# A change to a kernel

A Trainium2 kernel in raw Bass. Each change is traced through the code before it is run; then its result is given, and at the end why.

## The inputs

From the reference program:

~~~python
D_MODEL = 1024
BATCH = 1
SEQ = 1024
DEPTH = 1
D_MIX = D_MODEL
HEAD_DIM = 64
NSA_HEADS = 8
NSA_KV_HEADS = 2
NSA_GROUP = NSA_HEADS // NSA_KV_HEADS
D_NSA = NSA_HEADS * HEAD_DIM
D_KV = NSA_KV_HEADS * HEAD_DIM
D_CONV = D_MIX - D_NSA
CONV_GROUPS = D_CONV // HEAD_DIM
CONV_WIDTH = 3
N_BRANCH = 3
ROPE_THETA = 500000.0
ROT_DIM = HEAD_DIM // 4
CMP_LEN = 32
CMP_STRIDE = 16
CMP_HIDDEN = 2 * HEAD_DIM
SEL_BLOCK = 64
SEL_TOPK = 16
WINDOW = 512
Q_BLOCK = 64
EPS = 1e-6
NEG_INF = -1e30
FORCE_SCORE = 1e9
SPLIT_SIZES = (D_NSA, 6 * D_KV, N_BRANCH * NSA_HEADS, D_NSA, D_CONV, D_CONV, D_CONV, D_CONV)
D_IN = sum(SPLIT_SIZES)
SPLIT_POINTS = tuple(int(v) for v in np.cumsum(SPLIT_SIZES)[:-1])
kernel_name = "hybrid_nsa_shortconv_layer"
_drawn_inputs = setup_inputs
def setup_inputs(seed: int = 0) -> dict:
    key = jax.random.key(seed)
    ks = jax.random.split(key, 17)
    L = DEPTH
    def nrm(k, shape, scale):
        return jax.random.normal(k, shape, jnp.float32) * scale
    f_in = CMP_LEN * HEAD_DIM
    return {
        "x": nrm(ks[0], (BATCH, SEQ, D_MODEL), 1.0),
        "norm_w": 1.0 + nrm(ks[1], (L, D_MODEL), 0.01),
        "w_in": nrm(ks[2], (L, D_MODEL, D_IN), D_MODEL ** -0.5),
        "q_norm_w": 1.0 + nrm(ks[3], (L, HEAD_DIM), 0.01),
        "k_norm_w": 1.0 + nrm(ks[4], (L, N_BRANCH, HEAD_DIM), 0.01),
        "cmp_k_pos": nrm(ks[5], (L, CMP_LEN, HEAD_DIM), 0.02),
        "cmp_k_w1": nrm(ks[6], (L, f_in, CMP_HIDDEN), f_in ** -0.5),
        "cmp_k_b1": nrm(ks[7], (L, CMP_HIDDEN), 0.01),
        "cmp_k_w2": nrm(ks[8], (L, CMP_HIDDEN, HEAD_DIM), CMP_HIDDEN ** -0.5),
        "cmp_v_pos": nrm(ks[9], (L, CMP_LEN, HEAD_DIM), 0.02),
        "cmp_v_w1": nrm(ks[10], (L, f_in, CMP_HIDDEN), f_in ** -0.5),
        "cmp_v_b1": nrm(ks[11], (L, CMP_HIDDEN), 0.01),
        "cmp_v_w2": nrm(ks[12], (L, CMP_HIDDEN, HEAD_DIM), CMP_HIDDEN ** -0.5),
        "conv_w": nrm(ks[13], (L, CONV_WIDTH, D_CONV), CONV_WIDTH ** -0.5),
        "conv_b": nrm(ks[14], (L, D_CONV), 0.01),
        "w_out": nrm(ks[15], (L, D_MIX, D_MODEL), D_MIX ** -0.5),
    }
def setup_inputs(seed=0):
    import zlib
    import numpy as np
    out = dict(_drawn_inputs(seed))
    spreads = {}
    factors = {'norm_w': 6.551,
     'q_norm_w': 64.0,
     'k_norm_w': 64.0,
     'cmp_k_pos': 64.0,
     'cmp_k_b1': 64.0,
     'cmp_v_pos': 64.0,
     'cmp_v_b1': 200.0,
     'conv_b': 200.0,
     'cmp_k_w1': 7.113,
     'cmp_k_w2': 7.083,
     'cmp_v_w1': 6.85,
     'cmp_v_w2': 5.699}
    for name, (base, spread) in spreads.items():
        noise = np.random.default_rng([zlib.crc32(name.encode()), seed]).standard_normal(out[name].shape)
        drawn = base * np.exp(spread * noise) if base else spread * noise
        out[name] = __import__('jax').numpy.asarray(drawn.astype(out[name].dtype))
    for name, factor in factors.items():
        out[name] = (out[name] * factor).astype(out[name].dtype)
    return out
~~~

## The kernel

This version passes the check below. Parts that the changes do not touch are left out, as marked.

~~~python
from contextlib import ExitStack
import numpy as np
import concourse.bass as bass
from concourse import mybir
F32 = mybir.dt.float32
F32R = mybir.dt.float32r
BF16 = mybir.dt.bfloat16
U16 = mybir.dt.uint16
ALU = mybir.AluOpType
ACT = mybir.ActivationFunctionType
AX = mybir.AxisListType
P = 128
# ... lines 13 to 16 left out
HD = 64
# ... lines 18 to 148 left out
    for hf in range(2):
        assert step_of(16 * TILES.index(("cb", t, 2328 + P * t)) + 8 * hf + 7) >= c + 2 + 2 * hf
WOUT_STEP = step_of(OUT_0 - 9) + 1
LAST_STEPS = (output_step(2 * LAST) + 6, output_step(2 * LAST + 1))
def wout_at(k):
    return [j for j in range(2 * NK) if WOUT_STEP + j // 2 == k]
def wout_piece(j):
    n, k = divmod(j, NK)
    return KT_ORDER[k], slice(n * 512, (n + 1) * 512)
def transposes_until():
    tp, pt, at, pv = 1, 0, {}, {}
    for k in range(STEPS):
        n, t = turns_at(k)
        if n is not None:
            tp += len(t)
            pt += len(t)
            at[n], pv[n] = tp, pt
        if queries_at(k) is not None:
            tp += 1
    return at, pv
def hybrid_layer(nc: bass.Bass, x, xcm, wpack, wside, wout, normw, qnorm, knorm, par, const, maskc, out):
    with ExitStack() as ctx:
        def sb(name, shape, dt=F32, c=ctx):
            return c.enter_context(nc.sbuf_tensor(name, shape, dt))
        cst = sb("cst", [P, NC_])
        maskb = sb("maskb", [P, NB_], BF16)
        gate = sb("gate", [P, NT, 3 * HEADS])
        kend = sb("kend", [P, GROUPS, P + CB], F32R)
        vcmp = sb("vcmp", [P, GROUPS, P], F32R)
        nmax = sb("nmax", [P, 4, 2])
        psums = sb("psums", [P, 4, 2])
        precip = sb("precip", [P, 4, 2])
        prm = sb("prm", [P, NPAR])
        zeros = sb("zeros", [P, 512], BF16)
        nw = sb("nw", [P, NK])
        with ExitStack() as c:
            xlow = sb("xlow", [P, 4, SEQ], F32, c)
        kst = sb("kst", [P, 2, GROUPS, SEQ], F32R)
        val = sb("val", [P, 2, NT, GROUPS, P], F32R)
        mixn = sb("mixn", [P, 4, SEQ])
        with ExitStack() as c:
            xc = sb("xc", [P, 2, 16, P], F32R, c)
        mixc = sb("mixc", [P, 4, SEQ])
        qp = sb("qp", [P, 16 * 512])
        with ExitStack() as c:
            hh = sb("hh", [P, NK, SEQ], F32R, c)
            hl = sb("hl", [P, NK, SEQ], F32R, c)
        with ExitStack() as c:
            woh = sb("woh", [P, NK, DM], F32R, c)
            wol = sb("wol", [P, NK, DM], F32R, c)
            with ExitStack() as d:
                wh, wl = [None, None], [None, None]
                for s in (1, 0):
                    wh[s] = sb(f"wh{s}", [P, NK * (256 + 24 * s)], F32R, d)
                    wl[s] = sb(f"wl{s}", [P, NK * (256 + 24 * s)], F32R, d)
                sq = sb("sq", [P, 2, 512], F32, d)
                hnorm = sb("hnorm", [P, 4, HD], F32, d)
                w2h = sb("w2h", [P, 2, HD], F32R, d)
                w2l = sb("w2l", [P, 2, HD], F32R, d)
                stat = sb("stat", [P, 5, NSTAT], F32, d)
                qtmp = sb("qtmp", [P, 4 * 256], F32, d)
                hid = sb("hid", [P, 4, P], F32, d)
                ckr = sb("ckr", [P, 2, HD], F32, d)
                cksq = sb("cksq", [P, HD], F32, d)
                cktmp = sb("cktmp", [P, 4, ROT], F32, d)
                hbias = sb("hbias", [P, 2], F32, d)
            with ExitStack() as d:
                fh, fl = [None] * 3, [None] * 3
                for s in range(3):
                    fh[s] = sb(f"fh{s}", [P, 512], F32R, d)
                    fl[s] = sb(f"fl{s}", [P, 512], F32R, d)
                fraw = [sb(f"fraw{s}", [P, 512], F32, d) for s in range(2)]
            with ExitStack() as d:
                xo = [sb(f"xo{s}", [P, 512], F32, d) for s in range(2)]
                msh = sb("msh", [P, NK, P], F32R, d)
                msl = sb("msl", [P, NK, P], F32R, d)
                wor = [None, None] + [sb(f"wor{s}", [P, 512], F32, d) for s in (2, 3)]
                qd = sb("qd", [P, GH, 2, HD], F32, d)
                qh = sb("qh", [P, GH, P], F32R, d)
                ql = sb("ql", [P, GH, P], F32R, d)
                pth = [sb(f"pth{s}", [P, 512], F32R, d) for s in range(2)]
# ... lines 230 to 235 stand in the diff
                    wor[0], wor[1] = (sb(f"wor{s}", [P, 512], F32, f) for s in (0, 1))
        with ExitStack() as c:
            pj = [c.enter_context(nc.psum_tensor(f"pj{s}", [P, 512], F32)) for s in range(4)]
            xt = [c.enter_context(nc.psum_tensor(f"xt{s}", [P, 512], F32)) for s in range(4)]
        with ExitStack() as c:
            sc = [c.enter_context(nc.psum_tensor(f"sc{s}", [P, 1024], F32)) for s in range(2)]
            tp = [c.enter_context(nc.psum_tensor(f"tp{s}", [P, 512], F32)) for s in range(2)]
            po = c.enter_context(nc.psum_tensor("po", [P, 512], F32))
            pf = c.enter_context(nc.psum_tensor("pf", [P, 512], F32))
        def sem(name):
            return ctx.enter_context(nc.semaphore(name))
        const_in, param_in, normw_in = sem("const_in"), sem("param_in"), sem("normw_in")
        x_in = [sem(f"x_in{s}") for s in range(NK + 3)]
        raw_in = [sem(f"raw_in{s}") for s in range(4)]
        scratch_set, zeros_set = sem("scratch_set"), sem("zeros_set")
        masks_in, w2_hi, w2_ready = sem("masks_in"), sem("w2_hi"), sem("w2_ready")
        x_sq, sq_added, sums_turned = sem("x_sq"), sem("sq_added"), sem("sums_turned")
        x_sum, x_std, r_ready = sem("x_sum"), sem("x_std"), sem("r_ready")
        rb_ready, rb_turned = sem("rb_ready"), sem("rb_turned")
        hh_ready, hl_ready, q_low = sem("hh_ready"), sem("hl_ready"), sem("q_low")
        xs_ready, hs_ready, ls_ready = sem("xs_ready"), sem("hs_ready"), sem("ls_ready")
        q_sums = sem("q_sums")
        wh_ready, wl_ready = sem("wh_ready"), sem("wl_ready")
        item_done, act_rel, dve_rel = sem("item_done"), sem("act_rel"), sem("dve_rel")
        sq_ready, sq_read = sem("sq_ready"), sem("sq_read")
        head_std = sem("head_std")
        th_ready, q_normed = sem("th_ready"), sem("q_normed")
        blocks_ready, xch_ready, xcl_ready = sem("blocks_ready"), sem("xch_ready"), sem("xcl_ready")
        hid_done, hid_pre, hid_tanh, hid_act = sem("hid_done"), sem("hid_pre"), sem("hid_tanh"), sem("hid_act")
        hdh_ready, hdl_ready, cmp_done = sem("hdh_ready"), sem("hdl_ready"), sem("cmp_done")
        ck_raw, ck_std, cv_hi, cv_ready = sem("ck_raw"), sem("ck_std"), sem("cv_hi"), sem("cv_ready")
        ck_sum = sem("ck_sum")
        keys_normed, kt_done, kt_hi, kt_ready = sem("keys_normed"), sem("kt_done"), sem("kt_hi"), sem("kt_ready")
        gate_raw, gate_tanh = sem("gate_raw"), sem("gate_tanh")
        dve_chain, pool_chain = sem("dve_chain"), sem("pool_chain")
        fraw_in = [sem(f"fraw_in{s}") for s in range(2)]
        fh_ready, fl_ready, half_used = sem("fh_ready"), sem("fl_ready"), sem("half_used")
        f_done, f_tanh, cz_done = sem("f_done"), sem("f_tanh"), sem("cz_done")
        f_free = [sem(f"f_free{s}") for s in range(2)]
        conv_first, conv_done = sem("conv_first"), sem("conv_done")
        wor_in = [sem(f"wor_in{s}") for s in range(4)]
        woh_ready, wol_ready = sem("woh_ready"), sem("wol_ready")
        qd_ready, qh_ready, kend_ready = sem("qd_ready"), sem("qh_ready"), sem("kend_ready")
        s_done, max_ready, exp_done = sem("s_done"), sem("max_ready"), sem("exp_done")
        recip_ready, factor_ready = sem("recip_ready"), sem("factor_ready")
        p_act, p_dve, cmp_scaled = sem("p_act"), sem("p_dve"), sem("cmp_scaled")
        tp_done, tp_read, pth_ready = sem("tp_done"), sem("tp_read"), sem("pth_ready")
        pv_done, ot_copied, o_read, mix_ready = sem("pv_done"), sem("ot_copied"), sem("o_read"), sem("mix_ready")
        msh_ready, msl_ready = sem("msh_ready"), sem("msl_ready")
        last_hi, last_lo = sem("last_hi"), sem("last_lo")
        out_done, out_ready, mixc_used = sem("out_done"), sem("out_ready"), sem("mixc_used")
        xo_in = [sem(f"xo_in{s}") for s in range(2)]
        stored = [sem(f"stored{s}") for s in range(2)]
        ident = cst[:, C_ID:C_ID + P]
        causal = lambda n: maskb[:, B_SEL + SEQ - n * P:B_SEL + SEQ]
        banded = maskb[:, B_WIN:B_CMP]
        blocked = maskb[:, B_CMP:NB_].rearrange("p (t c) -> p t c", t=NT)
        xch, xcl = xc[:, 0], xc[:, 1]
        hdh, hdl = kend[:, 0, 0:P], kend[:, 1, 0:P]
        tiles = lambda ap, t: ap[:, t * P:(t + 1) * P]
        raw = [qp[:, 512 * s:512 * (s + 1)] for s in range(4)]
        stage = qp[:, 4 * 512:8 * 512]
        qn = qp[:, 8 * 512:16 * 512].rearrange("p (t c) -> p t c", t=NT)
        krows = [mixn[:, 2:4, :].rearrange("p a s -> p (a s)"), stage]
        krows = [v.rearrange("p (t g u d) -> p t g u d", t=NT, g=GROUPS, u=2) for v in krows]
        blocks = [mixn[:, 2 * f:2 * f + 2, :] for f in range(2)]
        xsq = [mixn[:, 0, :], mixn[:, 1, :], mixn[:, 2, :]]
        sums = mixn[:, 0, :]
        rb = mixn[:, 1, :].rearrange("p (t c) -> p t c", t=NT)
        xk = lambda k: xlow[:, k, :] if k < 4 else mixc[:, k - 4, :]
        qbank = lambda t: pj[t] if t < 4 else xt[t - 4]
        cmp_bank = [xt[3][:, 0:HD], xt[2][:, 256:256 + HD]]
        tp_end, pv_end = transposes_until()
        first_item = [sum(items_of(a) for a in range(e)) for e in range(NE + 1)]
        releases, ra, rd = [], 0, 0
        kind_of = [kind for kind, *_ in ENTRIES for _ in range(ITEMS.get(kind, 4))]
        for kind, *_ in ENTRIES:
            for _ in range(ITEMS.get(kind, 4)):
                ra += kind in ("q", "kv", "kc")
                rd += kind in ("kv", "kc", "z")
# ... lines 316 to 493 left out
        def _(act):
            A = nc.scalar.activation
            def weights(p):
# ... lines 497 to 503 left out
                nc.scalar.copy(wh[s][:, c:c + w], raw[p % 4][:, 0:w]).then_inc(wh_ready, 1)
# ... lines 505 to 515 left out
            def scaled_hi(hf, ks):
                cols = slice(hf * 512, (hf + 1) * 512)
                act.wait_ge(item_done, first_item[E_KV1] + 4 * (hf + 1))
                for k in ks:
                    act.wait_ge(xs_ready, 8 * hf + k + 1)
                    nc.scalar.copy(hh[:, k, cols], xk(k)[:, cols]).then_inc(hs_ready, 1)
            def item(e, m):
# ... lines 523 to 526 left out
                if kind in ("q", "kv"):
# ... lines 528 to 530 left out
                    if kind == "q":
                        A(sq[:, tk % 2, :], bank[:, :], ACT.Square).then_inc(sq_ready, 1)
                        nc.scalar.copy(qn[:, m, :], bank[:, :]).then_inc(act_rel, 1)
# ... lines 534 to 541 left out
                elif kind == "kc":
                    f, hf = divmod(m, 2)
                    o, s = (0, 16) if hf == 0 else (496, 0)
                    nc.scalar.copy(blocks[f][0:HD, 0, hf * 512:(hf + 1) * 512], bank[0:HD, :])
                    nc.scalar.copy(blocks[f][HD:P, 0, o:o + 512 - s], bank[0:HD, s:512]).then_inc(act_rel, 1)
# ... lines 547 to 552 left out
            def key_hi(n, dst):
                act.wait_ge(kt_done, n + 1)
                nc.scalar.copy(dst, xt[n % 2][:, :]).then_inc(kt_hi, 1)
# ... lines 556 to 562 left out
            def block_hi(f):
# ... lines 564 to 568 left out
                for g in range(GROUPS):
                    nc.scalar.copy(o[:, :, g], v[:, :, g]).then_inc(xch_ready, 1)
            def half_hi(h):
                act.wait_ge(fraw_in[h % 2], 16 * (h // 2 + 1))
                half_free(act, h)
                nc.scalar.copy(fh[h % 3][:, :], fraw[h % 2][:, :]).then_inc(fh_ready, 1)
# ... lines 575 to 592 left out
            nc.scalar.copy(w2h[:, :, :], prm[:, P_W2:P_W2 + 128].rearrange("p (f d) -> p f d", f=2)).then_inc(w2_hi, 1)
# ... lines 594 to 613 left out
            def queries(u):
# ... lines 615 to 618 left out
                nc.scalar.copy(qh[:, :, :], tp[tpn % 2][:, :].rearrange("p (h q) -> p h q", h=GH)).then_inc(qh_ready, 1)
# ... lines 620 to 646 left out
            block_hi(1)
            act.wait_ge(cmp_done, 1)
            A(cksq[:, :], cmp_bank[0], ACT.Square).then_inc(ck_raw, 1)
            nc.scalar.copy(ckr[:, 0, :], cmp_bank[0]).then_inc(ck_raw, 1)
            act.wait_ge(ck_sum, 1)
            root(S_CK, 1, HD, ck_std)
            keys_hi(0, 4, 1)
            item(E_Z, 1)
            keys_hi(2, 4, 1)
            item(E_Z, 2)
            hidden(1)
            act.wait_ge(kt_done, 9)
            nc.scalar.copy(kend[:, :, P:P + CB], xt[0][:, 0:P].rearrange("p (g c) -> p g c", g=GROUPS)).then_inc(kt_hi, 1)
            for h in range(2):
                half_hi(h)
            item(E_Z, 3)
            act.wait_ge(cmp_done, 2)
            for g in range(GROUPS):
                for r in (0, CB):
                    ins = nc.scalar.copy(vcmp[r:r + CB, g, 0:HD], cmp_bank[1][g * HD:(g + 1) * HD, :])
            ins.then_inc(cv_hi, 1)
            act.wait_ge(gate_raw, NT)
            A(gate[:, :, :], gate[:, :, :], ACT.Tanh, scale=0.5).then_inc(gate_tanh, 1)
            half_hi(2)
            def side(f):
                kind, t, _ = TILES[f // 2]
                cols = slice(f % 2 * 512, (f % 2 + 1) * 512)
                if kind in ("z", "cz"):
                    act.wait_ge(f_done, f + 1)
                    if kind == "cz" and 2 * t + f % 2:
                        act.wait_ge(cz_done, 2 * t + f % 2)
                    if kind == "z" and f >= 1:
                        bank_free(act, f - 1)
                    A(th[:, :], side_bank(f), ACT.Tanh, scale=0.5).then_inc(f_tanh, 1)
                elif kind == "ch":
                    act.wait_ge(f_done, f + 1)
                    nc.scalar.copy(mixc[:, t, cols], side_bank(f)).then_inc(f_free[bank_of(f)], 1)
                elif kind == "cc" and f % 2 == 1:
                    bank_free(act, f - 1)
                    bank_free(act, f)
                    A(mixc[:, t, :], ub[:, 2:2 + SEQ], ACT.Identity, scale=prm[:, P_CW + 3 * t + 2:P_CW + 3 * t + 3],
                      bias=prm[:, P_CB + t:P_CB + t + 1]).then_inc(conv_first, 1)
            def exponentials(s):
                w, h = divmod(s, 4)
                i, g = UNITS[w // 2]
                act.wait_ge(max_ready, s + 1)
                if h == 0 and w >= 2:
                    act.wait_ge(tp_done, tp_end[w - 2])
                if w % 2 == 0:
                    o = sel_column(i)
                    A(sel_probs(i, h), sc[s % 2][:, o:o + (i + 1) * P], ACT.Exp, scale=-1.0,
                      bias=nmax[:, s % 4, 0:1], accum_out=psums[:, s % 4, 0:1]).then_inc(exp_done, 1)
                else:
                    e = end_column(i)
                    A(cmp_probs(i, h), sc[s % 2][:, e + P:e + P + CB], ACT.Exp, scale=-1.0,
                      bias=nmax[:, s % 4, 1:2], accum_out=psums[:, s % 4, 1:2])
                    A(win_probs(i, h), sc[s % 2][:, win_column(i):e + P], ACT.Exp, scale=-1.0,
                      bias=nmax[:, s % 4, 0:1], accum_out=psums[:, s % 4, 0:1]).then_inc(exp_done, 1)
            def prob_hi(kind):
                nonlocal tpn, ptn
                act.wait_ge(tp_done, tpn + 1)
                if ptn >= 2:
                    act.wait_ge(pv_done, ptn - 1)
                if kind == "c":
                    nc.scalar.copy(pth[ptn % 2][0:CB, :], tp[tpn % 2][0:CB, :])
                    nc.scalar.copy(pth[ptn % 2][CB:P, :], tp[tpn % 2][0:CB, :]).then_inc(pth_ready, 1)
                else:
                    nc.scalar.copy(pth[ptn % 2][:, :], tp[tpn % 2][:, :]).then_inc(pth_ready, 1)
                tpn += 1
                ptn += 1
            queries(0)
            side(0)
            for k in range(STEPS):
                _, turned = turns_at(k)
                if 1 <= k <= NS:
                    exponentials(k - 1)
                for kind, _ in turned[:1]:
                    prob_hi(kind)
                u = output_at(k)
                if u is not None:
# ... lines 727 to 735 stand in the diff
                for kind, _ in turned[1:]:
                    prob_hi(kind)
                s = k - 2
                if 0 <= s < NS and s % 4 in ACT_HEADS:
                    act.wait_ge(factor_ready, len(ACT_HEADS) * (s // 4) + ACT_HEADS.index(s % 4) + 1)
                    A(main_probs(s), main_probs(s), ACT.Copy, scale=precip[:, s % 4, 0:1]).then_inc(p_act, 1)
                for f in side_ends(k, 1):
                    if f < NF:
                        side(f)
                for h in halves_at(k):
                    half_hi(h)
                for j in wout_at(k):
                    kt, cols = wout_piece(j)
                    act.wait_ge(wor_in[j % 4], 16 * (j // 4 + 1))
                    act.wait_ge(f_done, NF - 1 if j < NK else NF)
                    nc.scalar.copy(woh[:, kt, cols], wor[j % 4][:, :]).then_inc(woh_ready, 1)
                m = mixn_half_at(k)
                if m is not None:
                    act.wait_ge(mix_ready, 2 * m + 2)
                    if m >= 1:
                        act.wait_ge(out_done, 2 * m)
                    nc.scalar.copy(msh[:, 0:4, :], mixn[:, :, m * P:(m + 1) * P]).then_inc(msh_ready, 1)
                if k in LAST_STEPS:
                    g = LAST_STEPS.index(k)
                    act.wait_ge(mix_ready, 2 * LAST + g + 1)
                    if g == 0:
                        act.wait_ge(out_done, 2 * LAST)
                    nc.scalar.copy(msh[:, 2 * g:2 * g + 2, :], mixn[:, 2 * g:2 * g + 2, LAST * P:]).then_inc(last_hi, 1)
                m = mixc_half_at(k)
                if m is not None:
                    if m == 0:
                        act.wait_ge(f_done, NF)
                        act.wait_ge(cz_done, 8)
                    else:
                        act.wait_ge(mixc_used, m)
                    nc.scalar.copy(msh[:, 4:8, :], mixc[:, :, m * P:(m + 1) * P]).then_inc(msh_ready, 1)
                if queries_at(k) is not None:
                    queries(queries_at(k))
        @block.vector
        def _(dve):
            V = nc.vector
            chain = 0
            def link(ins):
                nonlocal chain
                chain += 1
                ins.then_inc(dve_chain, 1)
                dve.wait_ge(dve_chain, chain)
            def inv_std(lo, n, width, ready, count):
                s = lambda r: stat[:, r, lo:lo + n]
                dve.wait_ge(ready, count)
                V.tensor_scalar(s(3), s(0), 1.0 / width, EPS, ALU.mult, ALU.add)
                link(V.reciprocal(s(2), s(1)))
                link(V.tensor_tensor(s(4), s(2), s(2), ALU.mult))
                link(V.scalar_tensor_tensor(s(4), s(4), -0.5, s(3), ALU.mult, ALU.mult))
                link(V.scalar_tensor_tensor(s(2), s(4), 1.5, s(2), ALU.add, ALU.mult))
            def rope(v, cos, sin, tmp):
                a, b = v[..., 0:ROT], v[..., ROT:2 * ROT]
                V.tensor_tensor(tmp[0], a, cos, ALU.mult)
                V.tensor_tensor(tmp[1], b, sin, ALU.mult)
                V.tensor_tensor(tmp[2], b, cos, ALU.mult)
                link(V.tensor_tensor(tmp[3], a, sin, ALU.mult))
                V.tensor_tensor(a, tmp[0], tmp[1], ALU.subtract)
                return V.tensor_tensor(b, tmp[2], tmp[3], ALU.add)
            def item(e, m):
                kind, _, _, idx = ENTRIES[e]
                n = first_item[e] + m
                bank = pj[n % 4]
                if kind == "q":
                    dve.wait_ge(sq_ready, m + 1)
                    V.tensor_reduce(stat[:, 0, 8 * m:8 * m + 8], sq[:, m % 2, :].rearrange("p (h d) -> p h d", h=8),
                                    AX.X, ALU.add).then_inc(sq_read, 1)
                    return
                if kind == "kv":
                    tk = NT + NT * idx + m
                    lo = S_KV + 16 * idx + 2 * m
                    dve.wait_ge(sq_ready, tk + 1)
                    V.tensor_reduce(stat[:, 0, lo:lo + 2], sq[:, tk % 2, 0:128].rearrange("p (h d) -> p h d", h=2),
                                    AX.X, ALU.add).then_inc(sq_read, 1)
                    dve.wait_ge(act_rel, releases[n][0])
                    raw_v = bank[:, 128:256].rearrange("p (g d) -> p g d", g=GROUPS)
# ... lines 816 to 829 left out
                elif kind == "z":
                    dve.wait_ge(th_ready, m + 1)
                    V.scalar_tensor_tensor(mixn[:, 2 * idx + f, cols], sq[:, 0, :], 1.0, bank[:, :], ALU.add, ALU.mult)\
# ... lines 833 to 842 left out
            def channel_add(k):
# ... lines 844 to 846 left out
                V.tensor_tensor(sums, sums, xsq[1 + k % 2], ALU.add).then_inc(sq_added, 1)
# ... lines 848 to 879 left out
            for hf in range(2):
                ins = V.tensor_reduce(stat[:, 0, S_X + 4 * hf:S_X + 4 * hf + 4],
                                      xt[hf][:, :].rearrange("p (t c) -> p t c", t=4), AX.X, ALU.add)
# ... lines 883 to 955 left out
            def hidden(f):
                dve.wait_ge(hid_done, f + 1)
                link(V.tensor_copy(hid[:, 1], xt[2][:, 0:P]))
                link(V.tensor_tensor(hid[:, 0], xt[2][:, P:2 * P], hid[:, 1], ALU.add))
                link(V.tensor_tensor(hbias[:, f:f + 1], hid[:, 0, CB - 1:CB], prm[:, P_B1 + f:P_B1 + f + 1], ALU.add))
                V.tensor_scalar(hid[:, 0], hid[:, 0], hbias[:, f:f + 1], None, ALU.add).then_inc(hid_pre, 1)
                dve.wait_ge(hid_tanh, f + 1)
                V.scalar_tensor_tensor(hid[:, 2], hid[:, 1], 1.0, hid[:, 0], ALU.add, ALU.mult).then_inc(hid_act, 1)
# ... lines 964 to 990 left out
            V.tensor_reduce(stat[:, 0, S_CK:S_CK + 1], cksq[:, :], AX.X, ALU.add).then_inc(ck_sum, 1)
# ... lines 992 to 1013 left out
            link(V.tensor_scalar(gate[:, :, :], gate[:, :, :], 0.5, 0.5, ALU.mult, ALU.add))
            g0 = gate[:, 0, :].rearrange("p (h b) -> p h b", b=3)[:, :, 0]
            link(V.tensor_scalar(g0, g0, cst[:, C_VALID:C_VALID + 1], None, ALU.mult))
            def side(f):
# ... lines 1018 to 1020 left out
                if kind == "z":
                    dve.wait_ge(f_tanh, f + 1)
                    V.scalar_tensor_tensor(mixn[:, t, cols], th[:, :], 1.0, side_bank(f), ALU.add, ALU.mult)\
# ... lines 1024 to 1030 left out
                            dve.wait_ge(conv_done, t)
                    V.tensor_tensor(ub[:, 2 + f % 2 * 512:2 + (f % 2 + 1) * 512], side_bank(f), mc, ALU.mult)\
                        .then_inc(f_free[bank_of(f)], 1)
                elif kind == "cb":
                    dve.wait_ge(f_done, f + 1)
                    if f % 2:
                        dve.wait_ge(conv_done, t + 1)
                    V.tensor_tensor(mc, side_bank(f), mc, ALU.mult).then_inc(f_free[bank_of(f)], 1)
                elif kind == "cz":
                    dve.wait_ge(f_tanh, 4 + 2 * t + f % 2 + 1)
                    V.scalar_tensor_tensor(th[:, :], th[:, :], 1.0, side_bank(f), ALU.add, ALU.mult)\
                        .then_inc(f_free[bank_of(f)], 1)
                    bank_free(dve, f)
                    V.scalar_tensor_tensor(mc, th[:, :], 0.5, mc, ALU.mult, ALU.mult).then_inc(cz_done, 1)
            def convolve(t, j):
                lo, tap = j // 2 * 512, 1 - j % 2
                y = mixc[:, t, lo:lo + 512]
                cw = prm[:, P_CW + 3 * t + tap:P_CW + 3 * t + tap + 1]
                if j == 0:
                    dve.wait_ge(conv_first, t + 1)
                ins = V.scalar_tensor_tensor(y, ub[:, tap + lo:tap + lo + 512], cw, y, ALU.mult, ALU.add)
                if j < 3:
                    link(ins)
                else:
                    ins.then_inc(conv_done, 1)
            def scale(s):
                w, h = divmod(s, 4)
                i, g = UNITS[w // 2]
                b = w % 2
                main = gate_of(s, 2 if b else 1)
                factor = precip[:, s % 4, 0:1]
                if b and w >= 3:
                    dve.wait_ge(cmp_scaled, 4 * (w // 2))
                dve.wait_ge(exp_done, s + 1)
                V.reciprocal(precip[:, s % 4, 0:1 + b], psums[:, s % 4, 0:1 + b]).then_inc(recip_ready, 1)
                dve.wait_ge(recip_ready, s + 1)
                if h in ACT_HEADS:
                    V.tensor_tensor(factor, factor, main, ALU.mult).then_inc(factor_ready, 1)
                else:
                    p = main_probs(s)
                    V.tensor_scalar(p, p, factor, main, ALU.mult, ALU.mult).then_inc(p_dve, 1)
            def masked_maxima(row, mask, most):
                return V.tensor_tensor_reduce(row, row, mask, -1.0, -NEG, ALU.add, ALU.min, most)
            def maxima(s):
                w, _ = divmod(s, 4)
                i, g = UNITS[w // 2]
                dve.wait_ge(s_done, s + 1)
                if w % 2 == 0:
                    o = sel_column(i)
                    masked_maxima(sc[s % 2][:, o:o + (i + 1) * P], causal(i + 1), nmax[:, s % 4, 0:1]).then_inc(max_ready, 1)
                else:
                    e = end_column(i)
                    masked_maxima(sc[s % 2][:, e + P:e + P + CB], blocked[:, i, :], nmax[:, s % 4, 1:2])
                    masked_maxima(sc[s % 2][:, win_column(i):e + P], banded if i >= WT else causal(i + 1),
                                  nmax[:, s % 4, 0:1]).then_inc(max_ready, 1)
            def prob_lo(kind):
                nonlocal tpn, ptn
                dve.wait_ge(pth_ready, ptn + 1)
                if kind == "c":
                    low = pth[ptn % 2][CB:P, :]
                    V.tensor_tensor(low, tp[tpn % 2][0:CB, :], low.bitcast(F32), ALU.subtract).then_inc(tp_read, 1)
                else:
                    V.tensor_tensor(ptl[ptn % 2][:, :], tp[tpn % 2][:, :], pth[ptn % 2][:, :].bitcast(F32),
                                    ALU.subtract).then_inc(tp_read, 1)
                tpn += 1
                ptn += 1
            def residual(c):
                dve.wait_ge(out_done, c + 1)
                dve.wait_ge(xo_in[c % 2], 16 * (c // 2 + 1))
                V.tensor_tensor(xo[c % 2][:, :], side_bank(NF + c), xo[c % 2][:, :], ALU.add).then_inc(out_ready, 1)
            queries(0)
            side(0)
            dve.wait_ge(masks_in, 16)
            for k in range(STEPS):
                if k < NS:
                    maxima(k)
                _, turned = turns_at(k)
                for kind, _ in turned[:1]:
                    prob_lo(kind)
                u = output_at(k)
# ... lines 1111 to 1118 stand in the diff
                    convolve(t, j)
                for f in side_ends(k, 0):
                    if f < NF:
                        side(f)
                for c in out_ends(k, 0):
                    residual(c)
                if u is not None:
                    i, g = UNITS[u]
                    dve.wait_ge(o_read, u + 1)
                    mx = mixn[:, 2 * g:2 * g + 2, i * P:(i + 1) * P]
                    V.scalar_tensor_tensor(mx, mx, 0.5, ot[:, :, :], ALU.mult, ALU.mult).then_inc(mix_ready, 1)
                for kind, _ in turned[1:]:
                    prob_lo(kind)
                for f in side_ends(k, 1):
                    if f < NF:
                        side(f)
                for c in out_ends(k, 1):
                    residual(c)
                if k == 1:
                    scale_q(1)
                if k == 2:
                    rotate_q(1)
                if k in LAST_STEPS:
                    g = LAST_STEPS.index(k)
                    dve.wait_ge(last_hi, g + 1)
                    V.tensor_tensor(msl[:, 2 * g:2 * g + 2, :], mixn[:, 2 * g:2 * g + 2, LAST * P:],
                                    msh[:, 2 * g:2 * g + 2, :].bitcast(F32), ALU.subtract).then_inc(last_lo, 1)
                if queries_at(k) is not None:
                    queries(queries_at(k))
        @block.tensor
        def _(pe):
            MM = nc.tensor.matmul
            def three(dst, lh, ll, rh, rl, start, stop):
                MM(dst, lh, rh, start=start, stop=False)
                MM(dst, lh, rl, start=False, stop=False)
                return MM(dst, ll, rh, start=False, stop=stop)
            def sums_transposes():
                pe.wait_ge(const_in, 16)
                pe.wait_ge(sq_added, NK - 1)
                for hf in range(2):
                    pe.wait_ge(act_rel, 5 + hf)
                    for j in range(4):
                        ins = nc.tensor.transpose(xt[hf][:, j * P:(j + 1) * P], tiles(sums, 4 * hf + j), ident)
                    ins.then_inc(sums_turned, 1)
            def rows_transposes():
                for hf in range(2):
                    pe.wait_ge(act_rel, 7 + hf)
                    pe.wait_ge(rb_ready, hf + 1)
                    for j in range(4):
                        ins = nc.tensor.transpose(xt[2 + hf][:, j * P:(j + 1) * P], rb[:, 4 * hf + j, :], ident)
                    ins.then_inc(rb_turned, 1)
            def query_weights(k):
                return slice(k % 4 * 512, (k % 4 + 1) * 512)
            def query_wide(k):
                c = query_weights(k)
                pe.wait_ge(wh_ready, k + 1)
                for t in range(NT):
                    if t == 0 or (k == 0 and t % 2 == 0):
                        pe.wait_ge(hh_ready, k + 4 if k else t // 2 + 1)
                    MM(qbank(t)[:, :], hh[:, k, t * P:(t + 1) * P], wh[k // 4][:, c], start=k == 0, stop=False)
                for t in range(NT):
                    if t == 0 or (k == 0 and t % 2 == 0):
                        pe.wait_ge(hl_ready, k + 4 if k else t // 2 + 1)
                    MM(qbank(t)[:, :], hl[:, k, t * P:(t + 1) * P], wh[k // 4][:, c], start=False, stop=False)
                pe.wait_ge(wl_ready, k + 1)
                for t in range(NT):
                    ins = MM(qbank(t)[:, :], hh[:, k, t * P:(t + 1) * P], wl[k // 4][:, c], start=False, stop=False)
                if k == 3:
                    ins.then_inc(q_low, 1)
            def query_tile(t):
                for k in range(Q_WIDE, NK):
                    if t == 0:
                        pe.wait_ge(wh_ready, k + 1)
                        pe.wait_ge(hh_ready, k + 4)
                        pe.wait_ge(wl_ready, k + 1)
                        pe.wait_ge(hl_ready, k + 4)
                    c = query_weights(k)
                    ins = three(qbank(t)[:, :], hh[:, k, t * P:(t + 1) * P], hl[:, k, t * P:(t + 1) * P],
                                wh[k // 4][:, c], wl[k // 4][:, c], False, k == NK - 1)
                ins.then_inc(item_done, 1)
# ... lines 1199 to 1378 left out
            def flush():
# ... lines 1380 to 1386 left out
                if first:
                    if n >= 2:
                        pe.wait_ge(o_read, n // 2)
                    else:
                        pe.wait_ge(cv_ready, 1)
                if kind == "c":
                    MM(po[:, :], vcmp[:, g, :], pth[pt % 2][:, :], start=False, stop=True).then_inc(pv_done, 1)
                    return
                v = val[:, "sw".index(kind), j, g, :]
                MM(po[:, :], v, pth[pt % 2][:, :], start=first, stop=False)
                MM(po[:, :], v, ptl[pt % 2][:, :], start=False, stop=False).then_inc(pv_done, 1)
# ... lines 1398 to 1488 left out
~~~

## The check

Each version is built for the chip and then run in the instruction-level simulator with its race detector on. The run must end, and the outputs must be finite and agree with the reference within bounds. A version can fail by a data race, a semaphore race, a deadlock, NaN or inf, wrong values, a read of memory that it has not written, or a refusal by the build. The simulator fills memory that was never written with NaN and refuses most reads of bytes that still belong to an earlier tile.

## Change 1, to the kernel above

~~~diff
--- before.py
+++ after.py
@@ -230,6 +230,7 @@
                 ptl = [sb(f"ptl{s}", [P, 512], F32R, d) for s in range(2)]
                 ot = sb("ot", [P, 2, P], F32, d)
                 th = sb("th", [P, 512], F32, d)
+                oc = sb("oc", [P, 512], F32, d)
                 with ExitStack() as f:
                     ub = sb("ub", [P, SEQ + 2], F32, f)
                 with ExitStack() as f:
@@ -727,9 +728,7 @@
                     act.wait_ge(pv_done, pv_end[2 * u + 1])
                     if u >= 1:
                         act.wait_ge(mix_ready, u)
-                    o4 = po[:, :].rearrange("p (a b q) -> p a b q", a=2, b=2)
-                    nc.scalar.copy(ot[0:HD, :, :], o4[HD:P, :, 0, :])
-                    nc.scalar.copy(ot[HD:P, :, :], o4[0:HD, :, 1, :]).then_inc(ot_copied, 1)
+                    nc.scalar.copy(oc[:, :], po[:, :]).then_inc(ot_copied, 1)
                 for f in side_ends(k, 0):
                     if f < NF:
                         side(f)
@@ -1111,8 +1110,9 @@
                 if u is not None:
                     o4 = po[:, :].rearrange("p (a b q) -> p a b q", a=2, b=2)
                     dve.wait_ge(ot_copied, u + 1)
-                    V.tensor_tensor(ot[0:HD, :, :], o4[0:HD, :, 0, :], ot[0:HD, :, :], ALU.add)
-                    V.tensor_tensor(ot[HD:P, :, :], o4[HD:P, :, 1, :], ot[HD:P, :, :], ALU.add).then_inc(o_read, 1)
+                    c4 = oc[:, :].rearrange("p (a b q) -> p a b q", a=2, b=2)
+                    V.tensor_tensor(ot[0:HD, :, :], o4[0:HD, :, 0, :], c4[HD:P, :, 0, :], ALU.add)
+                    V.tensor_tensor(ot[HD:P, :, :], o4[HD:P, :, 1, :], c4[0:HD, :, 1, :], ALU.add).then_inc(o_read, 1)
                 if 1 <= k <= NS:
                     scale(k - 1)
                 for t, j in conv_pieces_at(k):
~~~

### Trace

1. Hunks in order.
   - Allocation: `oc`, [P, 512] F32, 2048 bytes per partition, is placed after `th` and before the stack holding `ub` and then `wor0`, `wor1`. Those three move up by 2048 bytes.
   - ACT: two half-partition, crossed copies of `po` into `ot` become one copy of all of `po` into `oc`, still with `ot_copied` +1.
   - DVE: the two adds take their second operand from `oc` at the opposite partition half instead of from `ot` in place, still with `o_read` +1 on the second.

2. Does 2 KiB more fit? Offsets inside the third inner stack, from its base: `xo` 0–4096, `msh` –8192, `msl` –12288, `wor2`/`wor3` –16384, `qd` –18432, `qh` –20480, `ql` –22528, `pth` –26624, `ptl` –30720, `ot` –31744, `th` –33792, `oc` –35840, `ub` –39944. The first inner stack starts at the same base: `wh1`, `wl1` 17920, `wh0`, `wl0` to 34304, `sq` to 38400, `hnorm` to 39424, `w2h` to 39936, `w2l` to 40448, then `stat`, `qtmp` (4096), `hid` (2048) and more. Without `stat` it already reaches 47496. The passing build holds that peak, so 39944 is below an established maximum. Space closes.

3. The move changes overlays. `oc` lies on 512 bytes of `wl0` and on `sq[:, 0]`. `ub` now lies on the rest of `sq`, on `hnorm`, `w2h` and 8 bytes of `w2l`. Can a late reader of these be hit?
   - `oc` is first written at the first `output_at(k)`, after `pv_done`. ACT's last printed `item(E_Z, 3)` is far earlier on its queue, and DVE's `th_ready` reads of `sq` feed `mixn` before the main loop's maxima, which ACT awaits through `max_ready`.
   - `ub` data is written by DVE in `side(f)` after PE work for that half. The `w2` products precede `cmp_done` 2, which ACT awaits before `side(0)`. PE's `f_done` increments for a later tile come after those products, and matmuls complete in program order by the Trainium skill's TensorE page.
   - `hnorm` readers are left out. `scale_q(1)` at k = 1 and `rotate_q(1)` at k = 2 stand in DVE's own stream. Tiles start with z halves (`f_tanh` offset 4 in "cz"), so "cc" comes after at least four halves.
   - The writer of the pad columns `ub[:, 0:2]`, now at 35840–35848 inside `sq[:, 0]`, is left out; its place relative to the last `sq` use cannot be settled here.

4. `wor0` and `wor1` end at 39936. They shared `ub`'s bytes before and still do, so their loads must already follow the convolution; the new bytes below them (the end of `sq`, `hnorm`, `w2h`) died before that.

5. Do the values survive? Old: `ot[0:64]` = `po[64:128, a, 0]` + `po[0:64, a, 0]`; `ot[64:128]` = `po[0:64, a, 1]` + `po[64:128, a, 1]`. New: `o4[0:HD, :, 0, :]` + `c4[HD:P, :, 0, :]`, and `o4[HD:P, :, 1, :]` + `c4[0:HD, :, 1, :]`. The sums are identical. All operands are [64, 2, 128]; the copy is [128, 512] both sides. `oc` is written in full before `ot_copied`.

6. Are crossed halves legal? Each add has one PSUM input and one SBUF input, so the rule against a second PSUM input is met. The Trainium skill's VectorE page refuses or hangs on two SBUF tensor inputs starting in different quadrants; there is only one here. Output start and input start differ, which that page does not call an error. Had the PSUM copy been replaced on both sides by `oc`, the rule would bite; it is not.

7. Reuse of `oc`, units 0, 1, u. At u = 0 there is no earlier reader. At u = 1 ACT waits `mix_ready` ≥ 1; DVE raises it after waiting `o_read` ≥ 1, raised by the second add reading `oc`, and the first add precedes it on a FIFO engine. At u the wait is `mix_ready` ≥ u, the same chain; the last unit has no different case.

8. `ot` is now DVE-only. The read after write is guarded by `dve.wait_ge(o_read, u + 1)`. For the next overwrite, DVE first waits `ot_copied` ≥ u + 1, whose ACT copy followed `mix_ready` ≥ u, raised by the last reader of `ot`. This also orders write after read by semaphore.

9. `po` bank: ACT reads after `pv_end[2 * u + 1]`, DVE after `ot_copied`, PE starts the next group after `o_read`. No two engines overlap. Counts per unit are unchanged, so no new wait can starve.

10. No fault follows from the printed lines. The riskiest access is the ACT write to `oc`, closed by `act.wait_ge(mix_ready, u)`; the residue is the shifted `ub` pad over `sq`, whose writer is unseen. The forecast is a pass.

Verdict before the run: it passes the check (chance of passing: 80 in 100).

### Result

The version passed the check.

## Why change 1 passed

A near version failed with a data race:

~~~text
RaceCondition: Single-core race (core 0)
WRITE(th) without proper synchronization with prior op READ(sq) which is DVE instruction #214, but this WRITE is only synchronized with DVE instructions through #213.
Prior Instruction I-2733 : DVE TensorScalarPtr wait:S[th_ready]>=4 out=[dt.float32@mixn_set+1536:[[4096, 128], [1, 512]]] in=[dt.float32@sq_set:[[1024, 128], [1, 512]], 1, dt.float32@pj3_set:[[512, 128], [1, 512]]] op0=AluOpType.add reverse0=False op1=AluOpType.mult reverse1=False apply_transpose=False is_tensor_scalar_addr=False is_scalar_tensor_tensor=True is_tensor_tensor_scan=False negate_second_output=False  update:S[dve_rel]++1
[cut]
~~~

From that version to this one:

~~~diff
--- before.py
+++ after.py
@@ -230,6 +230,6 @@
                 ptl = [sb(f"ptl{s}", [P, 512], F32R, d) for s in range(2)]
                 ot = sb("ot", [P, 2, P], F32, d)
+                th = sb("th", [P, 512], F32, d)
                 oc = sb("oc", [P, 512], F32, d)
-                th = sb("th", [P, 512], F32, d)
                 with ExitStack() as f:
                     ub = sb("ub", [P, SEQ + 2], F32, f)
~~~

The place most likely to break was the order of two allocations. Recounted from the base of the inner stack, `sq[:, 0]` occupies bytes 34304–36352. In this version `th` takes 31744–33792, clear of `sq`, and `oc` takes 33792–35840, over 1536 bytes of `sq[:, 0]`.

The near version swaps them, so `th` lands on 33792–35840. Its message names `WRITE(th)` against `READ(sq)` by DVE instruction #214 (`I-2733`, waiting on `th_ready` >= 4). The write is synchronized only through #213. The likely writer is ACT's first `Tanh` into `th` in `side(0)`. Its printed wait, `act.wait_ge(f_done, f + 1)`, does not cover DVE's last gate product that reads `sq`.

Here the later tile, `oc`, covers those bytes. ACT first writes it in the main loop, after `act.wait_ge(max_ready, s + 1)`. DVE raises `max_ready` from instructions behind that product on its strict FIFO queue.

The rule comes from the message: a write to reused bytes must be synchronized with the last reader of the earlier tile. Reuse of `oc` is kept by `act.wait_ge(mix_ready, u)`.

The trace in hindsight. The forecast was right. Step 3 decided it: it places `oc` over `sq[:, 0]` and closes the overlap through `max_ready`, which `oc`'s first write awaits and, by the near run, the `th` write did not. The offsets recount correctly: `th` to 33792, `oc` to 35840, `ub` to 39944.



Step 10 named reuse of `oc` as the riskiest access; the near run shows the overlay of `sq` was the tight spot. Steps 3 and 4 rested partly on left-out lines: the writer of the `ub` pad, the readers of `hnorm` and `w2h`, and the loads of `wor0` and `wor1`. The pass settles those doubts for the checker; no chip run is shown.

To carry over. When a new buffer goes into an overlaid SBUF stack, compute which old tile's bytes each buffer now covers, and check that its first writer waits for that tile's last reader; the order of two equal-sized allocations can decide this.
